# A change to a kernel

A Trainium2 kernel in raw Bass for eight cores. Each change is traced through the code before it is run; then its result is given, and at the end why.

## The inputs

From the reference program:

~~~python
D_MODEL = 1024
BATCH = 1
SEQ = 2048
DEPTH = 1
CONV_WIDTH = D_MODEL
CONV_K = 3
MLA_HEADS = 8
QK_NOPE = 128
QK_ROPE = 64
V_HEAD = 128
Q_LORA = 384
KV_LORA = 256
MLA_WIDTH = MLA_HEADS * V_HEAD
ROPE_THETA = 10000.0
Q_BLOCK = 128
EPS = 1e-6
_SEGMENTS = [CONV_WIDTH, CONV_WIDTH, CONV_WIDTH, CONV_WIDTH,
             Q_LORA, KV_LORA, QK_ROPE, MLA_WIDTH,
             D_MODEL, D_MODEL]
N_IN = int(sum(_SEGMENTS))
SPLIT_POINTS = [int(v) for v in np.cumsum(_SEGMENTS)[:-1]]
kernel_name = "hybrid_conv_mla_gated_merge"
_drawn_inputs = setup_inputs
def setup_inputs(seed: int = 0) -> dict:
    key = jax.random.key(seed)
    ks = jax.random.split(key, 20)
    f32 = jnp.float32
    def w(k, shape, fan_in):
        return jax.random.normal(k, shape, f32) * (fan_in ** -0.5)
    def gain(k, shape):
        return 1.0 + 0.01 * jax.random.normal(k, shape, f32)
    x = jax.random.normal(ks[0], (BATCH, SEQ, D_MODEL), f32)
    c = jax.random.normal(ks[1], (BATCH, D_MODEL), f32)
    positions = jnp.broadcast_to(jnp.arange(SEQ, dtype=jnp.int32)[None, :], (BATCH, SEQ))
    return {
        "x": x,
        "c": c,
        "positions": positions,
        "w_ada": w(ks[2], (DEPTH, D_MODEL, 3 * D_MODEL), D_MODEL) * 0.1,
        "b_ada": 0.01 * jax.random.normal(ks[3], (DEPTH, 3 * D_MODEL), f32),
        "g_pre": gain(ks[4], (DEPTH, D_MODEL)),
        "w_in": w(ks[5], (DEPTH, D_MODEL, N_IN), D_MODEL),
        "conv_w": w(ks[6], (DEPTH, CONV_K, CONV_WIDTH), CONV_K),
        "w_conv_out": w(ks[7], (DEPTH, CONV_WIDTH, D_MODEL), CONV_WIDTH),
        "g_q": gain(ks[8], (DEPTH, Q_LORA)),
        "w_uq": w(ks[9], (DEPTH, Q_LORA, MLA_HEADS * (QK_NOPE + QK_ROPE)), Q_LORA),
        "g_kv": gain(ks[10], (DEPTH, KV_LORA)),
        "w_ukv": w(ks[11], (DEPTH, KV_LORA, MLA_HEADS * (QK_NOPE + V_HEAD)), KV_LORA),
        "w_mla_out": w(ks[12], (DEPTH, MLA_WIDTH, D_MODEL), MLA_WIDTH),
        "w_out": w(ks[13], (DEPTH, D_MODEL, D_MODEL), D_MODEL),
        "g_post": gain(ks[14], (DEPTH, D_MODEL)),
    }
def setup_inputs(seed=0):
    import zlib
    import numpy as np
    out = dict(_drawn_inputs(seed))
    spreads = {}
    factors = {'b_ada': 5.474,
     'g_pre': 8.0,
     'g_q': 22.993,
     'w_uq': 6.15,
     'g_kv': 24.445,
     'w_ukv': 3.416,
     'w_mla_out': 3.444,
     'g_post': 64.0}
    for name, (base, spread) in spreads.items():
        noise = np.random.default_rng([zlib.crc32(name.encode()), seed]).standard_normal(out[name].shape)
        drawn = base * np.exp(spread * noise) if base else spread * noise
        out[name] = __import__('jax').numpy.asarray(drawn.astype(out[name].dtype))
    for name, factor in factors.items():
        out[name] = (out[name] * factor).astype(out[name].dtype)
    return out
~~~

## The kernel

This version passes the check below. Parts that the changes do not touch are left out, as marked.

~~~python
from contextlib import ExitStack
import numpy as np
import concourse.bass as bass
from concourse import mybir
CORES = 8
P = 128
SEQ, D = 2048, 1024
KD = D // P
SB = SEQ // P
RUN = P // CORES
OWN = SB * RUN
TB = OWN // P
CONV_K = 3
PAD = CONV_K - 1
HALO = SB * PAD
EXT = OWN + HALO
EXT_AT = [*range(0, EXT - P, P), EXT - P]
HEADS, NOPE, ROPE, VD = 8, 128, 64, 128
HALF = ROPE // 2
Q_LORA, KV_LORA = 384, 256
KQ, KL = Q_LORA // P, KV_LORA // P
KVW = KV_LORA + ROPE
EPS = 1e-6
ROPE_THETA = 10000.0
SCALE = float((NOPE + ROPE) ** -0.5)
MASKED = -3.0e38
CH = 512
# ... lines 28 to 31 left out
ACT = mybir.ActivationFunctionType
ALU = mybir.AluOpType
AX = mybir.AxisListType
C_BADA = 0
C_GPRE = C_BADA + 3 * KD
C_GQ = C_GPRE + KD
C_CONV = C_GQ + KQ
C_GPOST = C_CONV + CONV_K * KD
C_ROW = C_GPOST + KD
N_CST = C_ROW + 1
ROUND = 12582912.0
def _parts(x, bits, n):
    out = []
    for _ in range(n - 1):
        e = np.floor(np.log2(x))
        step = 2.0 ** (e - bits + 1)
        p = np.floor(x / step) * step
        out.append(float(p))
        x = x - p
    return out + [float(np.float32(x))]
TWO_PI = _parts(2.0 * np.pi, 8, 5)
TURN_STEPS = 2 + 2 * len(TWO_PI)
TAB_STEPS = 2 + 2 * TURN_STEPS + 1
TABLE = SB + TB
RAW = 4
RING, RING_F = 3, 5
RING_START = 6
START = RING + RING_START
AHEAD = 2
UNITS = []
TILES = []
FIRST = KQ + 4
H_GROUPS = [(0, 2), (2, 3), (3, 4), (4, 5), (5, 6), (6, 7), (7, 8)]
H_POOL = 7
BY_POOL = (2, 4)
START_LOW = {3: 0, 6: 1, 7: 2, 10: 3, 11: 4, 12: 5, 14: 6}
START_ROOT = 1
R_AT = 128
ADA_RAW = 7
START_LOADS = [("ada", 0), ("ada", 1), ("ada", 2), ("ada", 3), ("w1", 0), ("ada", 4), ("ada", 5), ("w1", 1), ("ada", 6),
               ("ada", 7), ("w1", 2), ("ada", 8), ("ada", 9), ("w1", 3), ("ada", 10), ("ada", 11), ("w1", 4), ("w1", 5),
               ("ada", 12), ("ada", 13), ("w1", 6), ("ada", 14), ("ada", 15), ("w1", 7), ("w1", 8)]
START_PRODUCTS = [(n, k) for n in range(3) for k in range(4)] + [(n, 4) for n in range(3)] + [(3, k) for k in range(5)] \
    + [(n, 5) for n in range(4)] + [(4, k) for k in range(6)] + [(5, k) for k in range(6)] + [(n, 6) for n in range(6)] \
    + [(6, k) for k in range(7)] + [(n, 7) for n in range(FIRST)]
EXTRA = {}
W_TILES = []
def _unit(kind, i, tile=None):
    if tile is not None and tile not in W_TILES:
        W_TILES.append(tile)
        TILES.append(tile)
    UNITS.append((kind, i, W_TILES.index(tile) if tile is not None else None))
def _plan():
# ... lines 85 to 88 left out
    for i in range(KD):
        for kind in "vcbz":
            _unit(kind, i, ("w1", w1))
            w1 += 1
            if (kind, i) == ("c", 1):
                _unit("qss", 0)
            if kind == "z" and i >= 1:
                TILES.append(("stat", 2 * (i - 1)))
                TILES.append(("stat", 2 * (i - 1) + 1))
    for kind in ("ga", "ya", "zz", "gb"):
        for j in range(KD):
            _unit(kind, j, ("w1", w1))
            w1 += 1
            if kind == "ga":
                TILES.append(("gate", j))
            if kind == "ya" and j < 2:
                TILES.append(("stat", SB - 2 + j))
            if kind == "ya" and j in (5, 6):
                _unit("gg", j - 5)
            if kind == "ga" and j in (1, 4, 7):
                _unit("kvb", j // 3)
    def keys(g):
        for a in (KL, *range(KL)):
            _unit("kt", (g, a))
    def queries(kind, half):
        for tb in range(TB):
            _unit(kind, (tb, half), ("qr", half) if kind == "qr" else None)
    for b in range(SB):
        _unit("kv", b, ("xt", b))
        if 4 <= b < SB - 1:
            EXTRA[len(UNITS) - 1] = [(b // 4 - 1, b % 4)]
        if b in (7, 11, 15):
            keys((b - 7) // 4)
        if b in (3, 7, 11, 15):
            for h in (b // 2 - 1, b // 2):
                _unit("q", h, ("uq", h // 2))
        if b in (6, 9):
            queries("qr", b // 8)
# ... lines 127 to 137 left out
KW_BEHIND = [("w1", 20 + 4 * part) for part in range(KL + 1)]
LAST_GATE = [t for t in W_TILES if t[0] == "w1"][-1]
W_FINAL = len(W_TILES)
# ... lines 141 to 143 left out
UNIT_AT = {(kind, i): n for n, (kind, i, _) in enumerate(UNITS)}
TILE_AT = {t: s for s, t in enumerate(TILES)}
W_AT = {t: j for j, t in enumerate(W_TILES)}
LAST_USE = {}
# ... lines 148 to 150 left out
N_UNITS = len(UNITS)
DEEP = 2 * RAW
DEEP_FROM, DEEP_TO = START + RAW, TILE_AT[("w1", KQ + 5 * KD)]
RAW_PLACE, RAW_TURN, RAW_BEFORE = [], [], []
# ... lines 155 to 163 left out
ROTARY = {}
# ... lines 165 to 167 left out
def tile_width(t):
    kind = t[0]
    if kind in ("uq", "qr"):
        return 2 * Q_LORA
    return 1024
def latent_columns(i):
    n = ROPE if i == KL else P
    return slice(i * P, i * P + n), slice(i * D, i * D + KD * n), n
OL_PAIRS = [[], [0], [1], [2, 3]]
OL_EARLY = SB - 2
F_EARLY = 2
A_UNITS = [[0, 1, 2, 3], [4, 5], [6, 7]] + [[b] for b in range(8, SB)]
EXP_AHEAD = 2
CHUNKS, GROUPS = [], []
# ... lines 182 to 191 left out
CHUNK_N, BANK_USE = {}, {}
# ... lines 193 to 198 left out
SCORE_USES = list(_uses)
SEGMENTS = {}
BLOCK_END = {}
# ... lines 202 to 207 left out
GROUP_N = {}
# ... lines 209 to 211 left out
GROUP_END = [max(s for (u, i, _), s in SEGMENTS.items() if GROUP_N[u, i] == n) for n in range(len(GROUP_N))]
# ... lines 213 to 233 left out
STEPS = attention_steps()
TURNS = {s[0:1] + s[1:]: n for n, s in enumerate(x for x in STEPS if x[0] in ("turn", "out"))}
P_LAST = {}
# ... lines 237 to 239 left out
def build(nc, xo, xtok, pos, cst, crow, gkv, invf, hmask, wada, xall, xt, w1, kvw, uq, qr, uk, uv, mo, wo, out):
    with ExitStack() as ctx:
        sem = lambda name: ctx.enter_context(nc.semaphore(name))
        sems = lambda name, n: [sem(f"{name}{i}") for i in range(n)]
        psum = ctx.enter_context(nc.psum_tensor("psum", [P, 8, CH], F32))
        base = (nc.sbuf_base + 63) // 64 * 64
        def at(name, kib, shape, dt=F32):
            return nc.alloc_sbuf_tensor_at(name, [P] + list(shape), dt, offset=base + int(kib * 1024))
        ones = at("ones", 0, [P])
        ident = at("ident", 0.5, [P])
        ident_b = at("ident_b", 1, [P], BF16)
        mask_b = at("mask_b", 1.25, [P], BF16)
        consts = at("consts", 1.5, [N_CST])
        ada = at("ada", 1.8125, [3 * KD])
        a_col = at("a_col", 1.90625, [KD])
        g_col = at("g_col", 1.9375, [KD])
        scale_b = at("scale_b", 2.78125, [KD])
        x_ss = at("x_ss", 1.96875, [SB])
        r_tok = at("r_tok", 2.03125, [SB])
        st_t = at("st_t", 2.09375, [3, SB])
        kv_ss = at("kv_ss", 2.28125, [SB])
        kv_t = at("kv_t", 2.34375, [4, SB])
        o_ss = at("o_ss", 2.59375, [TB, 2])
        o_t = at("o_t", 2.625, [TB, 4])
        half_mask = at("half_mask", 2.65625, [HALO])
        cos_t = at("cos_t", 2.8125, [TABLE, HALF])
        sin_t = at("sin_t", 5.0625, [TABLE, HALF])
        gkv_row = at("gkv_row", 7.3125, [KV_LORA])
        kv_bias = at("kv_bias", 8.3125, [KVW])
        gg = at("gg", 9.5625, [D])
        row_max = at("row_max", 7.3125, [SB, 4])
        row_sum = at("row_sum", 7.5625, [SB, 4])
# ... lines 272 to 275 left out
        R = 13.5625
# ... lines 277 to 317 left out
        lat = at("lat", R + 20, [8, KVW])
# ... lines 319 to 329 left out
        qt_hi = at("qt_hi", R, [KL, SB, HEADS, RUN], F32R)
        qt_lo = at("qt_lo", R + 16, [KL, SB, HEADS, RUN], F32R)
# ... lines 332 to 379 left out
        m_a_d = nc.dram_tensor("m_a_d", (P, KD, OWN), F32)
        zgate_d = nc.dram_tensor("zgate_d", (P, KD, OWN), F32)
        gate_b_d = nc.dram_tensor("gate_b_d", (P, KD, OWN), F32)
# ... lines 383 to 426 left out
        p_full = sem("p_full")
        p_free = sems("p_free", 8)
        u_act = sem("u_act")
# ... lines 430 to 439 left out
        lt_step = sem("lt_step")
        lt_root = sem("lt_root")
        lat_n = sem("lat_n")
# ... lines 443 to 472 left out
        blk = ctx.enter_context(nc.Block())
        def bank(n):
            return psum[:, n % 8, :]
        def wait_free(eng, n):
            eng.wait_ge(p_free[n % 8], n // 8 + 1)
        def free(ins, n):
            ins.then_inc(p_free[n % 8], 1)
        def unit(*key):
            return UNIT_AT[key]
        def w_split(j):
            if RING <= j < START:
                return start_hi[j - RING], start_lo[j - RING]
            if j < W_FINAL:
                slot = j if j < RING else (j - RING_START) % RING
                return w_hi[:, slot, :], w_lo[:, slot, :]
            f = j - W_FINAL
            return f_hi[:, f % RING_F, :], f_lo[:, f % RING_F, :]
        def w_buffer_free(eng, j):
# ... lines 491 to 493 left out
            if j < W_FINAL:
                before = j - RING if j >= START + RING else j - START
                eng.wait_ge(p_full, LAST_USE[before] + 1)
            elif f < 0:
                eng.wait_ge(s_full, len(CHUNK_N))
# ... lines 499 to 504 left out
        def raw_tile(s):
            place = RAW_PLACE[s]
            return raw_a[:, place, :] if place < RAW else raw_b[:, place - RAW, :]
        def tile_in(eng, t):
            if t[0] == "ada":
                eng.wait_ge(ada_in[t[1] % ADA_RAW], 16 * (t[1] // ADA_RAW + 1))
                return ada_raw[t[1] % ADA_RAW][:]
            s = TILE_AT[t]
            eng.wait_ge(raw_in[RAW_PLACE[s]], 16 * (RAW_TURN[s] + 1))
            return raw_tile(s)[:, 0:tile_width(t)]
        def stop_at(n):
            for m in range(n, -1, -1):
                if UNITS[m][2] is not None:
                    j = min(UNITS[m][2] + AHEAD, W_FINAL - 1)
                    if n < FIRST:
                        j = START + min(n, 1)
                    return TILE_AT[W_TILES[j]]
        ACT_UNITS = {}
        for n, (kind, i, _) in enumerate(UNITS):
# ... lines 524 to 526 left out
        def _(sp):
            def load_ada(i):
                if i >= ADA_RAW:
                    before = i - ADA_RAW
                    by_pool = sum(m <= before for m in BY_POOL)
                    if before in BY_POOL:
                        sp.wait_ge(prod_ready, by_pool)
                    else:
                        sp.wait_ge(ada_done, before + 1 - by_pool)
                sp.dma_start(ada_raw[i % ADA_RAW][:], wada[i]).then_inc(ada_in[i % ADA_RAW], 16)
            source = {"gate": wada, "stat": xall, "w1": w1, "xt": xt, "uq": uq, "qr": qr,
                      "uk": uk, "uv": uv, "mo": mo, "wo": wo}
            def load(s):
                kind, i = t = TILES[s]
                if RAW_PLACE[s] >= RAW and RAW_BEFORE[s] is None:
                    for j in (RING, RING + 1):
                        sp.wait_ge(p_full, LAST_USE[j] + 1)
                if RAW_BEFORE[s] is not None:
                    before = TILES[RAW_BEFORE[s]]
# ... lines 546 to 563 left out
            sp.dma_start(inv_f[:], invf.to_broadcast([P, HALF])).then_inc(pos_in, 16)
            sp.dma_start(gkv_row[:], gkv.to_broadcast([P, KV_LORA])).then_inc(pos_in, 16)
            for s, t in enumerate(TILES):
                if s < START:
# ... lines 568 to 574 left out
                if t == LAST_GATE:
                    for j in range(KD):
                        wait_free(sp, unit("ya", j))
                        wait_free(sp, unit("zz", j))
                    sp.dma_start(m_a_d.ap(), m_a[:]).then_inc(ma_out, 16)
                    sp.dma_start(zgate_d.ap(), zgate[:]).then_inc(zg_out, 16)
                if t == ("xt", 4):
                    for j in range(KD):
                        wait_free(sp, unit("gb", j))
                    sp.dma_start(gate_b_d.ap(), gate_b[:]).then_inc(gb_out, 16)
                if t == ("mo", 0):
                    sp.wait_ge(p_full, unit("q", HEADS - 1) + 1)
                    sp.wait_ge(zg_out, 16)
                    sp.dma_start(zgate2[:], zgate_d.ap()).then_inc(zg_in, 16)
# ... lines 589 to 602 left out
            sp.wait_ge(out_done, 16 * 2 * TB)
        def subtract(eng, out_, x, hi):
            return eng.tensor_tensor(out_, x, hi.bitcast(F32), ALU.subtract)
        def latents(heads, late):
            blocks = slice(OL_EARLY, SB) if late else slice(0, OL_EARLY)
            cols = slice(blocks.start * RUN, blocks.stop * RUN)
            return (o_lat[:, :, heads, blocks].rearrange("p a h b r -> p a h (b r)"),
                    ol_hi[:, :, heads, cols], ol_lo[:, :, heads, cols])
        def latents_low(eng, heads, part, signal):
            x, hi, lo = latents(heads, part == HEADS // 2)
            eng.wait_ge(ol_hi_r, part + 1)
            subtract(eng, lo, x, hi).then_inc(signal, 1)
        def two_heads(pair):
            return slice(2 * pair, 2 * pair + 2)
        @blk.gpsimd
        def _(pool):
            pool.memset(ones[:], 1.0).then_inc(ready, 1)
            pool.memset(ident[:], 0.0).then_inc(ready, 1)
            pool.memset(ident_b[:], 0.0).then_inc(ready, 1)
            pool.wait_ge(ready, 3)
# ... lines 623 to 651 left out
            def key_turn(g):
# ... lines 653 to 659 left out
                for b in range(4):
                    wait_free(pool, unit("kv", 4 * g + b))
                if g >= 1:
                    pool.wait_ge(key_turned, g)
# ... lines 664 to 668 left out
                if g >= 2:
                    pool.wait_ge(p_full, unit("kt", (g - 2, KL)) + 1)
                for d in range(2):
                    pool.tensor_tensor(k_rope[:, g % 2, :, d * ROPE:d * ROPE + HALF], rt_k[:, 0], rt_k[:, 1], ALU.subtract)
# ... lines 673 to 675 left out
            def product_of(m):
                x = tile_in(pool, ("ada", BY_POOL[m]))
                if m >= 1:
                    pool.wait_ge(ada_act, m)
                pool.tensor_tensor(product[:], x, c_row[:], ALU.mult).then_inc(prod_ready, 1)
            def h_low(k):
                pool.wait_ge(hhi_ready, k + 1)
                subtract(pool, h_lo[:, k, :], h_f[:, k, :], h_hi[:, k, :]).then_inc(hlo_p, 1)
            pool.wait_ge(crow_in, 16)
            product_of(0)
# ... lines 686 to 695 left out
        def _(act):
# ... lines 697 to 701 left out
            def prepare(t):
                kind, i = t
                if kind == "stat":
                    x = tile_in(act, t)
                    if i >= 1:
                        act.wait_ge(stat_done, i)
                    act.activation(junk_a[:], x, ACT.Square, accum_out=x_ss[:, i:i + 1]).then_inc(stat_done, 1)
                elif t in W_AT:
                    j = W_AT[t]
                    x = tile_in(act, t)
                    w_buffer_free(act, j)
                    act.activation(w_split(j)[0][:, 0:tile_width(t)], x, ACT.Copy).then_inc(whi, 1)
            def product_sum(m):
                act.wait_ge(prod_ready, m + 1)
                column = BY_POOL[m] // 2 + KD * (BY_POOL[m] % 2)
                act.activation(product[:], product[:], ACT.Copy, accum_out=ada[:, column:column + 1]).then_inc(ada_act, 1)
            def h_block(k):
                g = [g for g, (first, end) in enumerate(H_GROUPS) if first <= k < end][0]
                act.wait_ge(col_step, 2 * g + 3)
                act.wait_ge(xr_ready, 1 + k // (KD // 2))
                for dst in (h_hi, h_f):
                    ins = act.activation(dst[:, k, :], h_f[:, k, :], ACT.Identity, bias=ada[:, k:k + 1],
                                         scale=a_col[:, k:k + 1])
                ins.then_inc(hhi_ready, 1)
# ... lines 726 to 735 left out
            h_block(3)
            for k in range(4, KD):
                prepare(W_TILES[k - 1])
                if k == KD - 1:
                    prepare(W_TILES[FIRST])
                h_block(k)
            for j in range(FIRST + 1, START):
                prepare(W_TILES[j])
            def y_high(i):
                act.wait_ge(y_ready, i + 1)
                act.activation(y_hi[:, i, :], y_t[:, i % 2, :], ACT.Copy).then_inc(yhi_r, 1)
            def key_extra(g, s):
                if s == 1:
                    act.wait_ge(lt_step, 5 * g + 1)
                    act.activation(kv_t[:, 1, 4 * g:4 * g + 4], kv_t[:, 0, 4 * g:4 * g + 4], ACT.Sqrt).then_inc(lt_root, 1)
                if s == 2:
                    four = slice(4 * (g % 2), 4 * (g % 2) + 4)
                    act.wait_ge(lat_n, 4 * g + 4)
                    act.activation(kn_hi[:, 4 * g:4 * g + 4, :], lat[:, four, 0:KV_LORA], ACT.Copy).then_inc(kn_hi_r, 1)
            place = START
            for n, (kind, i, _) in enumerate(UNITS):
                while place <= stop_at(n - 1 if n == unit("kv", SB - 1) else n):
                    prepare(TILES[place])
                    place += 1
                if kind == "qlat":
                    act.wait_ge(p_full, n + 1)
                    act.activation(q_lat[:, i, :], bank(n)[:, 0:OWN], ACT.Copy)
                    free(act.activation(q_sq[:, i, :], bank(n)[:, 0:OWN], ACT.Square), n)
                elif kind == "v":
                    if i == 2:
                        act.wait_ge(qs_step, 1)
                        act.activation(r_q[:, 1, :], r_q[:, 0, :], ACT.Sqrt).then_inc(qs_root, 1)
                    act.wait_ge(p_full, n + 1)
                    if i >= 2:
                        wait_free(act, unit("c", i - 2))
                    act.activation(v_t[:, i % 2, 0:OWN], bank(n)[:, 0:OWN], ACT.Copy).then_inc(u_act, 1)
                    if i == 3:
                        for k in range(KQ):
                            act.wait_ge(qn_f, k + 1)
                            act.activation(qn_hi[:, k, :], q_lat[:, k, :], ACT.Copy).then_inc(qn_hi_r, 1)
                elif kind == "c" and i == KD - 1:
                    act.wait_ge(tab_step, TAB_STEPS)
                    act.activation(s_half[:], ang[:], ACT.Sin, scale=0.5).then_inc(tab_sin, 1)
                    act.activation(sin_t[:], ang[:], ACT.Sin).then_inc(tab_sin, 1)
                elif kind == "b" and i >= 1:
                    y_high(i - 1)
                elif kind in ("z", "zz"):
                    act.wait_ge(p_full, n + 1)
                    if kind == "zz" and i < 2:
                        wait_free(act, unit("z", KD - 2 + i))
                    elif i >= 2:
                        wait_free(act, unit(kind, i - 2))
                    if kind == "z" and i >= 2:
                        act.wait_ge(y_ready, i - 1)
                    act.activation(sg_t[:, i % 2, :], bank(n)[:, 0:OWN], ACT.Sigmoid).then_inc(u_act, 1)
                elif kind in ("ga", "gb"):
                    if kind == "ga" and i == 2:
                        y_high(KD - 1)
                    act.wait_ge(p_full, n + 1)
                    dst = gate_a if kind == "ga" else gate_b
                    free(act.activation(dst[:, i, :], bank(n)[:, 0:OWN], ACT.Sigmoid), n)
                elif kind == "gg":
                    act.wait_ge(p_full, n + 1)
                    free(act.activation(gg[:, i * CH:(i + 1) * CH], bank(n), ACT.Copy), n)
                elif kind == "kvb":
                    cols, _, width = latent_columns(i)
                    act.wait_ge(p_full, n + 1)
                    free(act.activation(kv_bias[:, cols], bank(n)[:, 0:width], ACT.Copy), n)
                elif kind == "kv":
                    if i == 0:
                        act.wait_ge(st_step, 1)
                        act.activation(st_t[:, 1, :], st_t[:, 0, :], ACT.Sqrt).then_inc(st_root, 1)
                    wait_free(act, n)
                    if i >= 1:
                        act.wait_ge(lat_sq, i)
                    act.activation(junk_l[:], lat[:, i % 8, 0:KV_LORA], ACT.Square,
                                   accum_out=kv_ss[:, i:i + 1]).then_inc(lat_sq, 1)
                elif kind == "kt":
                    g, a = i
                    cols = slice(g * CH, (g + 1) * CH)
                    dst = kT_hi[:, a, cols] if a < KL else kr_hi[:, cols]
                    act.wait_ge(p_full, n + 1)
                    act.activation(dst, bank(n), ACT.Copy).then_inc(u_act, 1)
                elif kind == "q":
                    act.wait_ge(p_full, n + 1)
                    act.wait_ge(zg_out, 16)
                    act.wait_ge(ma_out, 16)
                    act.activation(qd_hi[:, i, :], bank(n)[:, 0:OWN], ACT.Copy).then_inc(u_act, 1)
                elif kind == "qrt":
                    tb, half = i
                    act.wait_ge(p_full, n + 1)
                    act.wait_ge(gb_out, 16)
                    dst = qr_s[:, 8 * tb:8 * tb + 8, 4 * half:4 * half + 4, :].rearrange("p b h r -> p h b r")
                    src = bank(n).rearrange("p (h b r) -> p h b r", h=4, b=8)
                    for h in range(4):
                        ins = act.activation(dst[:, h], src[:, h], ACT.Copy)
                    ins.then_inc(u_act, 1)
                elif kind == "qt":
                    h, a = i
                    act.wait_ge(p_full, n + 1)
                    if i == (0, 0):
                        act.wait_ge(gb_out, 16)
                    act.activation(qt_hi[:, a, :, h, :], bank(n)[:, 0:OWN].rearrange("p (b r) -> p b r", r=RUN),
                                   ACT.Copy).then_inc(u_act, 1)
                if n - 2 >= 0 and UNITS[n - 2][0] == "kvb":
                    part = UNITS[n - 2][1]
                    cols, part_i, _ = latent_columns(part)
                    act.wait_ge(kw_scaled, part + 1)
                    act.activation(kw_hi[:, :, cols], kw_raw[:, part_i].rearrange("p (k n) -> p k n", k=KD),
                                   ACT.Copy).then_inc(kw_hi_r, 1)
                for g, step in EXTRA.get(n, []):
                    key_extra(g, step)
            def exponentials(u, first, end):
                for b, c, s_bank, off, w in CHUNKS[u][first:end]:
                    if c == 0:
                        act.wait_ge(nm_ready, b + 1)
                    if off == 0 and u >= 2:
                        act.wait_ge(t_full, P_LAST[u - 2] + 1)
                    act.activation(probs[:, u % 2, off:off + w], psum[:, s_bank, 0:w], ACT.Exp,
                                   bias=neg_max[:, b:b + 1], scale=SCALE,
                                   accum_out=row_sum[:, b, c:c + 1]).then_inc(s_free[s_bank], 1)
            exponentials(0, 0, len(CHUNKS[0]))
            for what, u, i in STEPS:
                if what == "turn":
# ... lines 860 to 862 left out
                    if g >= 3:
                        act.wait_ge(pv_done, GROUP_END[g - 3] + 1)
                    act.activation(pt_hi[:, g % 3, 0:w], psum[:, 4 + k % 2, 0:w], ACT.Copy).then_inc(pt_hi_r, 1)
                    if len(A_UNITS[u]) == 1:
                        exponentials(u, i + EXP_AHEAD, i + EXP_AHEAD + 1)
                    if u == len(A_UNITS) - 1:
                        act.wait_ge(s_full, len(CHUNK_N))
                        early = TURNS["out", u - 1, OL_EARLY - 1]
                        act.wait_ge(t_free[early % 2], early // 2 + 1)
                        for pair in OL_PAIRS[i]:
                            x, hi, _ = latents(two_heads(pair), False)
                            act.activation(hi, x, ACT.Copy).then_inc(ol_hi_r, 1)
                        if i == HEADS // 2 - 1:
                            for f in range(F_EARLY):
                                prepare(W_TILES[W_FINAL + f])
                elif what == "out":
                    k = TURNS[what, u, i]
                    act.wait_ge(t_full, k + 1)
                    for a in range(KL):
                        ins = act.activation(o_lat[:, a, :, i, :],
                                             psum[:, 4 + k % 2, a * P:(a + 1) * P].rearrange("p (h r) -> p h r", r=RUN),
                                             ACT.Copy)
                    ins.then_inc(t_free[k % 2], 1)
                elif what == "softmax" and u + 1 < len(A_UNITS):
                    exponentials(u + 1, 0, EXP_AHEAD if len(A_UNITS[u + 1]) == 1 else len(CHUNKS[u + 1]))
            act.wait_ge(pv_done, len(SEGMENTS))
            act.wait_ge(t_free[(len(TURNS) - 1) % 2], (len(TURNS) + 1) // 2)
            x, hi, _ = latents(slice(0, HEADS), True)
            act.activation(hi, x, ACT.Copy).then_inc(ol_hi_r, 1)
            for f in range(F_EARLY, 4):
                prepare(W_TILES[W_FINAL + f])
            for h in range(HEADS):
                act.wait_ge(f_free[h % 4], h // 4 + 1)
                act.activation(o_hi[:, h, :], o_g[:, h, :], ACT.Copy).then_inc(og_hi_r, 1)
            prepare(W_TILES[W_FINAL + 4])
            for n in range(KD):
                prepare(W_TILES[W_FINAL + RING_F + n])
                act.wait_ge(m_ready, n + 1)
                act.activation(m_hi[:, n, :], m_a2[:, n, :], ACT.Copy).then_inc(m_hi_r, 1)
            for j in range(W_FINAL + RING_F + KD, len(W_TILES)):
                prepare(W_TILES[j])
# ... lines 904 to 914 left out
        def _(dve):
            def newton(r, root, mean, step, done):
                dve.reciprocal(r, root).then_inc(step, 1)
                dve.wait_ge(step, done + 1)
                dve.scalar_tensor_tensor(out=root, in0=r, scalar=-0.5, in1=r, op0=ALU.mult, op1=ALU.mult).then_inc(step, 1)
                dve.wait_ge(step, done + 2)
                dve.tensor_tensor(root, root, mean, ALU.mult).then_inc(step, 1)
                dve.wait_ge(step, done + 3)
                dve.scalar_tensor_tensor(out=r, in0=root, scalar=1.5, in1=r, op0=ALU.add, op1=ALU.mult).then_inc(step, 1)
                dve.wait_ge(step, done + 4)
# ... lines 925 to 927 left out
            def modulation(t, column, done):
                x = tile_in(dve, t)
                if done >= 1:
                    dve.wait_ge(ada_done if t[0] == "ada" else gate_done, done)
                dve.scalar_tensor_tensor(out=junk[:], in0=x, scalar=1.0, in1=c_row[:], op0=ALU.mult, op1=ALU.mult,
                                         accum_out=ada[:, column:column + 1])\
                   .then_inc(ada_done if t[0] == "ada" else gate_done, 1)
            def prepare(t):
                kind, i = t
                if kind == "gate":
                    modulation(t, 2 * KD + i, i)
                elif t in W_AT:
                    j = W_AT[t]
                    cols = slice(0, tile_width(t))
                    hi, lo = w_split(j)
                    dve.wait_ge(whi, j + 1)
                    subtract(dve, lo[:, cols], raw_tile(TILE_AT[t])[:, cols], hi[:, cols]).then_inc(wlo, 1)
            dve.tensor_scalar(scale_b[:], consts[:, C_BADA + KD:C_BADA + 2 * KD], 1.0, None, ALU.add).then_inc(col_step, 1)
            dve.wait_ge(col_step, 1)
# ... lines 947 to 954 left out
            def h_columns(g):
                first, end = H_GROUPS[g]
                last = 2 * end - 1
                dve.wait_ge(ada_done, last + 1 - sum(i <= last for i in BY_POOL))
                if sum(i <= last for i in BY_POOL):
                    dve.wait_ge(ada_act, sum(i <= last for i in BY_POOL))
                m = slice(first, end)
                dve.tensor_tensor(ada[:, m], ada[:, m], consts[:, C_BADA + first:C_BADA + end], ALU.add)
                dve.tensor_tensor(a_col[:, m], ada[:, KD + first:KD + end], scale_b[:, m], ALU.add).then_inc(col_step, 1)
                dve.wait_ge(col_step, 2 * g + 2)
                dve.tensor_tensor(a_col[:, m], a_col[:, m], consts[:, C_GPRE + first:C_GPRE + end], ALU.mult).then_inc(col_step, 1)
            def normed(half):
                dve.wait_ge(rb_ready, 1)
                rows = slice(half * KD // 2, (half + 1) * KD // 2)
                dve.tensor_tensor(h_f[:, rows, :], h_f[:, rows, :],
                                  psum[:, 7, R_AT:R_AT + EXT].unsqueeze(1).to_broadcast([P, KD // 2, EXT]),
                                  ALU.mult).then_inc(xr_ready, 1)
            def h_low(m):
                dve.wait_ge(hhi_ready, m + 1)
                subtract(dve, h_lo[:, m, :], h_f[:, m, :], h_hi[:, m, :]).then_inc(hlo_d, 1)
            dve.wait_ge(crow_in, 16)
            for i in range(2 * KD):
# ... lines 977 to 996 left out
            h_low(KD - 1)
            for j in range(FIRST, START):
                prepare(W_TILES[j])
            def y_low(i):
                dve.wait_ge(yhi_r, i + 1)
                subtract(dve, y_lo[:, i, :], y_t[:, i % 2, :], y_hi[:, i, :]).then_inc(ylo_r, 1)
            def key_extra(g, s):
                blocks = slice(4 * g, 4 * g + 4)
                four = slice(4 * (g % 2), 4 * (g % 2) + 4)
                if s == 0:
                    dve.wait_ge(lat_sq, 4 * g + 4)
                    dve.tensor_scalar(kv_t[:, 0, blocks], kv_ss[:, blocks], 1.0 / KV_LORA, EPS, ALU.mult, ALU.add).then_inc(lt_step, 1)
                if s == 1:
                    dve.wait_ge(lt_root, g + 1)
                    newton(kv_t[:, 2, blocks], kv_t[:, 1, blocks], kv_t[:, 0, blocks], lt_step, 5 * g + 1)
                    for b in range(4):
                        x = lat[:, 4 * (g % 2) + b, 0:KV_LORA]
                        dve.scalar_tensor_tensor(out=x, in0=x, scalar=kv_t[:, 2, 4 * g + b:4 * g + b + 1],
                                                 in1=gkv_row[:], op0=ALU.mult, op1=ALU.mult).then_inc(lat_n, 1)
                if s == (3 if g < SB // 4 - 2 else 2):
                    dve.wait_ge(kn_hi_r, g + 1)
                    subtract(dve, kn_lo[:, 4 * g:4 * g + 4, :], lat[:, four, 0:KV_LORA],
                             kn_hi[:, 4 * g:4 * g + 4, :]).then_inc(kn_lo_r, 1)
            place = START
            for n, (kind, i, _) in enumerate(UNITS):
                while place <= stop_at(n - 1 if n == unit("kv", SB - 1) else n):
                    prepare(TILES[place])
                    place += 1
                x = bank(n)[:, 0:OWN]
                if kind == "v":
                    if i == 6:
                        for k in range(KD):
                            ins = dve.tensor_scalar(b_bc[:, k, :], ones[:], ada[:, k:k + 1], None, ALU.mult)
                        ins.then_inc(bb_ready, 1)
# ... lines 1031 to 1037 left out
                    if i == 4:
                        for k in range(KQ):
                            dve.wait_ge(qn_hi_r, k + 1)
                            subtract(dve, qn_lo[:, k, :], q_lat[:, k, :], qn_hi[:, k, :]).then_inc(qn_lo_r, 1)
                    if i >= 2:
                        wait_free(dve, unit("c", i - 2))
                    dve.wait_ge(u_act, ACT_UNITS[n])
                    free(dve.tensor_tensor(v_t[:, i % 2, OWN:EXT], bank(n)[:, OWN:EXT], half_mask[:], ALU.mult), n)
                elif kind == "c":
                    dve.wait_ge(p_full, n + 1)
                    wait_free(dve, unit("v", i))
                    if i >= 1:
                        dve.wait_ge(cv_step, 3 * i)
# ... lines 1051 to 1065 left out
                elif kind == "b":
                    dve.wait_ge(p_full, n + 1)
                    dve.wait_ge(cv_step, 3 * i + 3)
                    free(dve.tensor_tensor(cv_t[:, i % 2, :], x, cv_t[:, i % 2, :], ALU.mult), n)
                    if i >= 1:
                        y_low(i - 1)
                elif kind == "z":
                    dve.wait_ge(u_act, ACT_UNITS[n])
                    if i >= 2:
                        dve.wait_ge(ylo_r, i - 1)
                    free(dve.tensor_tensor(y_t[:, i % 2, :], x, sg_t[:, i % 2, :], ALU.mult), n)
                    wait_free(dve, n)
                    wait_free(dve, unit("b", i))
                    dve.tensor_tensor(y_t[:, i % 2, :], y_t[:, i % 2, :], cv_t[:, i % 2, :], ALU.mult).then_inc(y_ready, 1)
                    if i == KD - 1:
# ... lines 1081 to 1090 left out
                elif kind == "ya":
                    if i == 3:
# ... lines 1093 to 1100 left out
                        ins.then_inc(diag_ready, 1)
                    dve.wait_ge(p_full, n + 1)
                    wait_free(dve, unit("ga", i))
                    free(dve.tensor_tensor(m_a[:, i, :], x, gate_a[:, i, :], ALU.mult), n)
                elif kind == "zz":
                    dve.wait_ge(u_act, ACT_UNITS[n])
                    free(dve.tensor_tensor(zgate[:, i, :], x, sg_t[:, i % 2, :], ALU.mult), n)
                elif kind == "kvb":
                    _, part_i, width = latent_columns(i)
                    dve.wait_ge(p_full, n + 1)
                    for k in range(KD):
                        cols = kw_raw[:, part_i][:, k * width:(k + 1) * width]
# ... lines 1113 to 1117 left out
                elif kind == "qss":
                    dve.wait_ge(p_full, n + 1)
                    free(dve.tensor_scalar(r_q[:, 0, :], x, 1.0 / Q_LORA, EPS, ALU.mult, ALU.add), n)
                    wait_free(dve, n)
                    dve.sem_inc(qs_step, 1)
                elif kind == "kv":
                    if i == 0:
                        dve.wait_ge(st_root, 1)
                        newton(r_tok[:], st_t[:, 1, :], st_t[:, 0, :], st_step, 1)
                        for j in range(KL + 1):
                            wait_free(dve, unit("kvb", j))
                        wait_free(dve, unit("zz", KD - 1))
                    if i >= 8 and i % 4 == 0:
                        dve.wait_ge(kn_lo_r, i // 4 - 1)
                        dve.wait_ge(kr_step, i // 4 - 1)
                    dve.wait_ge(p_full, n + 1)
                    free(dve.scalar_tensor_tensor(out=lat[:, i % 8, :], in0=bank(n)[:, 0:KVW], scalar=r_tok[:, i:i + 1],
                                                  in1=kv_bias[:], op0=ALU.mult, op1=ALU.add), n)
                elif kind == "kt":
                    g, a = i
                    cols = slice(g * CH, (g + 1) * CH)
                    hi, lo = (kT_hi[:, a, cols], kT_lo[:, a, cols]) if a < KL else (kr_hi[:, cols], kr_lo[:, cols])
                    dve.wait_ge(u_act, ACT_UNITS[n])
                    free(subtract(dve, lo, bank(n), hi), n)
                elif kind == "q":
                    dve.wait_ge(u_act, ACT_UNITS[n])
                    free(subtract(dve, qd_lo[:, i, :], x, qd_hi[:, i, :]), n)
                elif kind == "qr":
# ... lines 1146 to 1148 left out
                    c, s_ = (t[:, SB + tb, :].unsqueeze(1).to_broadcast([P, 4, HALF]) for t in (cos_t, sin_t))
                    dve.wait_ge(p_full, n + 1)
                    dve.wait_ge(rotated, ROTARY[i])
                    dve.tensor_tensor(rt[:, 0], q1, c, ALU.mult)
# ... lines 1153 to 1156 left out
                    if half:
                        dve.wait_ge(p_full, unit("qrt", (tb, 0)) + 1)
                    for d in range(2):
                        dve.tensor_tensor(q_rope[tb][:, :, d * ROPE:d * ROPE + HALF], rt[:, 0], rt[:, 1], ALU.subtract)
                        ins = dve.tensor_tensor(q_rope[tb][:, :, d * ROPE + HALF:(d + 1) * ROPE], rt[:, 2], rt[:, 3], ALU.add)
                    ins.then_inc(rotated, 1)
                elif kind == "qrt":
                    tb, half = i
                    dve.wait_ge(u_act, ACT_UNITS[n])
                    rows = slice(ROPE, P)
                    src = bank(n).rearrange("p (h b r) -> p h b r", h=4, b=8)
                    dst = qr_s[:, 8 * tb:8 * tb + 8, 4 * half:4 * half + 4, :].rearrange("p b h r -> p h b r")
                    for h in range(4):
                        ins = subtract(dve, dst[rows, h], src[rows, h], dst[rows, h])
                    free(ins, n)
                elif kind == "qt":
                    h, a = i
                    dve.wait_ge(u_act, ACT_UNITS[n])
                    if i in ((0, 0), (HEADS // 2, 1)):
                        groups = SB // 4 - 1 + a
                        dve.wait_ge(kn_lo_r, groups)
                        dve.wait_ge(kr_step, groups)
                    free(subtract(dve, qt_lo[:, a, :, h, :], x.rearrange("p (b r) -> p b r", r=RUN), qt_hi[:, a, :, h, :]), n)
                if n >= 3 and UNITS[n - 3][0] == "kvb":
                    part_n = UNITS[n - 3][1]
                    cols, part_i, _ = latent_columns(part_n)
                    dve.wait_ge(kw_hi_r, part_n + 1)
                    subtract(dve, kw_lo[:, :, cols], kw_raw[:, part_i].rearrange("p (k n) -> p k n", k=KD),
                             kw_hi[:, :, cols]).then_inc(kw_lo_r, 1)
                for g, step in EXTRA.get(n, []):
                    key_extra(g, step)
            maxima = [0]
            def row_maximum(u, i):
                b, c, s_bank, _, w = CHUNKS[u][i]
                dve.wait_ge(s_full, CHUNK_N[b, c] + 1)
                dve.tensor_reduce(row_max[:, b, c:c + 1], psum[:, s_bank, 0:w], AX.X, ALU.max).then_inc(mx_step, 1)
                maxima[0] += 1
                if c < b // 4:
# ... lines 1195 to 1216 left out
            for what, u, i in STEPS:
                if what == "scores":
                    row_maximum(u + 1, i)
                elif what == "turn":
                    k, g = TURNS[what, u, i], GROUP_N[u, i]
                    w = P * len(GROUPS[u][i])
                    dve.wait_ge(pt_hi_r, g + 1)
                    subtract(dve, pt_lo[:, g % 3, 0:w], psum[:, 4 + k % 2, 0:w], pt_hi[:, g % 3, 0:w]).then_inc(t_free[k % 2], 1)
                    if u == len(A_UNITS) - 1:
                        for pair in OL_PAIRS[i]:
# ... lines 1227 to 1231 left out
            def gated_low(h):
                dve.wait_ge(og_hi_r, h + 1)
                subtract(dve, o_lo[:, h, :], o_g[:, h, :], o_hi[:, h, :]).then_inc(og_lo_r, 1)
            def gated(h):
                dve.wait_ge(f_full, h + 1)
                if h == 0:
                    dve.wait_ge(zg_in, 16)
                dve.tensor_tensor(o_g[:, h, :], psum[:, h % 4, 0:OWN], zgate2[:, h, :], ALU.mult).then_inc(f_free[h % 4], 1)
# ... lines 1240 to 1251 left out
            def merged_low(n):
                dve.wait_ge(m_hi_r, n + 1)
                subtract(dve, m_lo[:, n, :], m_a2[:, n, :], m_hi[:, n, :]).then_inc(m_lo_r, 1)
            for n in range(KD):
                prepare(W_TILES[W_FINAL + RING_F + n])
# ... lines 1257 to 1271 left out
                def gained(f):
                    half = slice(f * CH, (f + 1) * CH)
                    dve.wait_ge(o_sq_r, 2 * tb + f + 1)
                    dve.tensor_tensor(o_fin[:, tb, half], psum[:, 2 * tb + f, :], gg[:, half], ALU.mult).then_inc(o_gained, 1)
# ... lines 1276 to 1291 left out
        def _(pe):
            def passes(out_, a, b, start, stop):
                pe.matmul(out_, a[0], b[1], start=start, stop=False)
                pe.matmul(out_, a[1], b[0], start=False, stop=False)
                return pe.matmul(out_, a[0], b[0], start=False, stop=stop)
# ... lines 1297 to 1308 left out
            def split_ready(j):
                pe.wait_ge(wlo, j + 1)
            def columns(pair, k, n=P):
                return tuple(x[:, k * n:(k + 1) * n] for x in pair)
            for n, k in START_PRODUCTS:
# ... lines 1314 to 1322 left out
                if k == KD - 1:
                    ins.then_inc(p_full, 1)
            for n, (kind, i, j) in enumerate(UNITS):
                if n < FIRST:
# ... lines 1327 to 1329 left out
                if j is not None:
                    split_ready(j)
                    w = w_split(j)
                o = bank(n)
                if kind in ("v", "c", "b", "z", "ga", "zz", "gb"):
                    width = EXT if kind in "vc" else OWN
                    for k in range(KD):
                        ins = passes(o[:, 0:width], columns(w, k), (h_hi[:, k, 0:width], h_lo[:, k, 0:width]),
                                     k == 0, k == KD - 1)
                elif kind == "ya":
                    for k in range(KD):
                        if i == 0:
                            pe.wait_ge(ylo_r, k + 1)
                        ins = passes(o[:, 0:OWN], columns(w, k), (y_hi[:, k, :], y_lo[:, k, :]), k == 0, k == KD - 1)
                elif kind == "qss":
                    for k in range(KQ):
                        wait_free(pe, unit("qlat", k))
                        ins = pe.matmul(o[:, 0:OWN], ones[:], q_sq[:, k, :], start=k == 0, stop=k == KQ - 1)
                elif kind == "gg":
                    pe.wait_ge(diag_ready, 3)
                    for k in range(4):
                        ins = pe.matmul(o[:, k * P:(k + 1) * P], ones[:], diag[:, 4 * i + k, :], start=True, stop=True,
                                        skip_group_check=True)
                elif kind == "kvb":
                    _, part_i, width = latent_columns(i)
                    x = kw_raw[:, part_i]
                    pe.wait_ge(kw_in, 16 * (KL + 1))
                    pe.wait_ge(bb_ready, 1)
                    for k in range(KD):
                        ins = pe.matmul(o[:, 0:width], b_bc[:, k, :], x[:, k * width:(k + 1) * width], start=k == 0,
                                        stop=k == KD - 1)
                elif kind == "kv":
                    if i == 0:
                        pe.wait_ge(kw_lo_r, KL + 1)
                    for k in range(KD):
                        ins = passes(o[:, 0:KVW], columns(w, k), (kw_hi[:, k, :], kw_lo[:, k, :]), k == 0, k == KD - 1)
                elif kind == "kt":
                    g, a = i
                    if a < KL:
                        pe.wait_ge(lat_n, 4 * g + 4)
                    else:
                        pe.wait_ge(key_turned, g + 1)
# ... lines 1372 to 1391 left out
                elif kind == "qt":
                    h, a = i
                    wait_free(pe, unit("q", h))
                    ins = passes(o[:, 0:OWN], columns(w, KL * (h % 4) + a), (qd_hi[:, h, :], qd_lo[:, h, :]), True, True)
                ins.then_inc(p_full, 1)
            for n in range(N_UNITS - 8, N_UNITS):
                wait_free(pe, n)
# ... lines 1399 to 1490 left out
def kernel(x, c, positions, w_ada, b_ada, g_pre, w_in, conv_w, w_conv_out, g_q, w_uq, g_kv, w_ukv,
# ... lines 1492 to 1496 left out
    def cols(v, n):
        return _np.ascontiguousarray(v.reshape(n, P).T)
    def tiles(w):
        k, n = w.shape
        return w.reshape(k // P, P, n // P, P).transpose(2, 1, 0, 3).reshape(n // P, P, k)
# ... lines 1502 to 1539 left out
        at = _np.concatenate([own, _np.maximum(halo, 0)])
# ... lines 1541 to 1553 left out
    for name, a in maps[0].items():
        args[name] = nc.dram_tensor(f"in_{name}", a.shape, _mybir.dt.from_np(a.dtype), kind="ExternalInput").ap()
    out = nc.dram_tensor("out", (TB, P, D), F32, kind="ExternalOutput").ap()
# ... lines 1557 to 1561 left out
~~~

## The check

Each version is built for the chip and then run in the instruction-level simulator with its race detector on. The run must end, and the outputs must be finite and agree with the reference within bounds. A version can fail by a data race, a semaphore race, a deadlock, NaN or inf, wrong values, a read of memory that it has not written, or a refusal by the build. The simulator fills memory that was never written with NaN and refuses most reads of bytes that still belong to an earlier tile.

## Change 1, to the kernel above

~~~diff
--- before.py
+++ after.py
@@ -107,6 +107,8 @@
                 _unit("gg", j - 5)
             if kind == "ga" and j in (1, 4, 7):
                 _unit("kvb", j // 3)
+            if (kind, j) == ("gb", 0):
+                _unit("gain", 0)
     def keys(g):
         for a in (KL, *range(KL)):
             _unit("kt", (g, a))
@@ -253,6 +255,7 @@
         ada = at("ada", 1.8125, [3 * KD])
         a_col = at("a_col", 1.90625, [KD])
         g_col = at("g_col", 1.9375, [KD])
+        k_gain = at("k_gain", 9.5, [KL])
         scale_b = at("scale_b", 2.78125, [KD])
         x_ss = at("x_ss", 1.96875, [SB])
         r_tok = at("r_tok", 2.03125, [SB])
@@ -748,6 +751,10 @@
                 if s == 1:
                     act.wait_ge(lt_step, 5 * g + 1)
                     act.activation(kv_t[:, 1, 4 * g:4 * g + 4], kv_t[:, 0, 4 * g:4 * g + 4], ACT.Sqrt).then_inc(lt_root, 1)
+                    act.wait_ge(lt_step, 5 * g + 5)
+                    for b in range(4):
+                        x = lat[:, 4 * (g % 2) + b, 0:KV_LORA]
+                        act.activation(x, x, ACT.Copy, scale=kv_t[:, 2, 4 * g + b:4 * g + b + 1]).then_inc(lat_n, 1)
                 if s == 2:
                     four = slice(4 * (g % 2), 4 * (g % 2) + 4)
                     act.wait_ge(lat_n, 4 * g + 4)
@@ -794,6 +801,10 @@
                     act.wait_ge(p_full, n + 1)
                     dst = gate_a if kind == "ga" else gate_b
                     free(act.activation(dst[:, i, :], bank(n)[:, 0:OWN], ACT.Sigmoid), n)
+                elif kind == "gain":
+                    act.wait_ge(p_full, n + 1)
+                    free(act.activation(k_gain[:], bank(n)[:, 0:KL * P].rearrange("p (a n) -> p a n", a=KL)[:, :, 0],
+                                        ACT.Copy), n)
                 elif kind == "gg":
                     act.wait_ge(p_full, n + 1)
                     free(act.activation(gg[:, i * CH:(i + 1) * CH], bank(n), ACT.Copy), n)
@@ -835,8 +846,9 @@
                     act.wait_ge(p_full, n + 1)
                     if i == (0, 0):
                         act.wait_ge(gb_out, 16)
+                        wait_free(act, unit("gain", 0))
                     act.activation(qt_hi[:, a, :, h, :], bank(n)[:, 0:OWN].rearrange("p (b r) -> p b r", r=RUN),
-                                   ACT.Copy).then_inc(u_act, 1)
+                                   ACT.Copy, scale=k_gain[:, a:a + 1]).then_inc(u_act, 1)
                 if n - 2 >= 0 and UNITS[n - 2][0] == "kvb":
                     part = UNITS[n - 2][1]
                     cols, part_i, _ = latent_columns(part)
@@ -881,7 +893,7 @@
                     for a in range(KL):
                         ins = act.activation(o_lat[:, a, :, i, :],
                                              psum[:, 4 + k % 2, a * P:(a + 1) * P].rearrange("p (h r) -> p h r", r=RUN),
-                                             ACT.Copy)
+                                             ACT.Copy, scale=k_gain[:, a:a + 1])
                     ins.then_inc(t_free[k % 2], 1)
                 elif what == "softmax" and u + 1 < len(A_UNITS):
                     exponentials(u + 1, 0, EXP_AHEAD if len(A_UNITS[u + 1]) == 1 else len(CHUNKS[u + 1]))
@@ -1009,10 +1021,6 @@
                 if s == 1:
                     dve.wait_ge(lt_root, g + 1)
                     newton(kv_t[:, 2, blocks], kv_t[:, 1, blocks], kv_t[:, 0, blocks], lt_step, 5 * g + 1)
-                    for b in range(4):
-                        x = lat[:, 4 * (g % 2) + b, 0:KV_LORA]
-                        dve.scalar_tensor_tensor(out=x, in0=x, scalar=kv_t[:, 2, 4 * g + b:4 * g + b + 1],
-                                                 in1=gkv_row[:], op0=ALU.mult, op1=ALU.mult).then_inc(lat_n, 1)
                 if s == (3 if g < SB // 4 - 2 else 2):
                     dve.wait_ge(kn_hi_r, g + 1)
                     subtract(dve, kn_lo[:, 4 * g:4 * g + 4, :], lat[:, four, 0:KV_LORA],
@@ -1176,7 +1184,9 @@
                         groups = SB // 4 - 1 + a
                         dve.wait_ge(kn_lo_r, groups)
                         dve.wait_ge(kr_step, groups)
-                    free(subtract(dve, qt_lo[:, a, :, h, :], x.rearrange("p (b r) -> p b r", r=RUN), qt_hi[:, a, :, h, :]), n)
+                    free(dve.scalar_tensor_tensor(out=qt_lo[:, a, :, h, :], in0=x.rearrange("p (b r) -> p b r", r=RUN),
+                                                  scalar=k_gain[:, a:a + 1], in1=qt_hi[:, a, :, h, :].bitcast(F32),
+                                                  op0=ALU.mult, op1=ALU.subtract), n)
                 if n >= 3 and UNITS[n - 3][0] == "kvb":
                     part_n = UNITS[n - 3][1]
                     cols, part_i, _ = latent_columns(part_n)
@@ -1345,6 +1355,9 @@
                     for k in range(KQ):
                         wait_free(pe, unit("qlat", k))
                         ins = pe.matmul(o[:, 0:OWN], ones[:], q_sq[:, k, :], start=k == 0, stop=k == KQ - 1)
+                elif kind == "gain":
+                    for a in range(KL):
+                        ins = pe.transpose(o[:, a * P:(a + 1) * P], gkv_row[:, a * P:(a + 1) * P], ident[:])
                 elif kind == "gg":
                     pe.wait_ge(diag_ready, 3)
                     for k in range(4):
~~~

### Trace

1. Hunks in order.
 - `_plan`: one new unit `("gain", 0)` after `("gb", 0)`, with no weight tile.
 - `build`: `k_gain = at("k_gain", 9.5, [KL])`, 8 bytes per partition.
 - ACT `key_extra` s == 1: waits `lt_step` for `5 * g + 5`, then scales four `lat` blocks in place and increments `lat_n`.
 - ACT unit `gain`: copies two strided PSUM columns to `k_gain`, then frees the bank.
 - ACT `qt`: waits for the gain bank; `qt_hi` takes `scale=k_gain[:, a:a + 1]`.
 - ACT `out`: `o_lat` takes the same scale.
 - DVE `key_extra`: loses the four multiplications by `gkv_row` with their `lat_n` increments.
 - DVE `qt`: the subtract becomes `scalar_tensor_tensor`.
 - PE unit `gain`: two transposes of `gkv_row` halves.

2. Unit insertion. Call the gain unit m. `gb1` to `gb7` are m+1 to m+7, and `kv0` is m+8, on the same bank as gain. `UNIT_AT`, `LAST_USE` and `EXTRA` are keyed from the list, and W tile order is unchanged. `stop_at` steps back over units whose tile is None. The `n - 2` and `n - 3` tests look for `kvb` and do not count gain. `ACT_UNITS` is filled in lines left out; gain increments only `p_free`, which fits a list of the kinds that increment `u_act`. Nothing printed breaks on the shift.

3. PE gain. `gkv_row[:, a*P:(a+1)*P]` is [128, 128], every row equal because the DMA broadcasts it. Its transpose has out[p, n] = gkv[a*128+p] for every n. Outputs occupy columns 0 to 127 and 128 to 255 of one bank, 1 KiB of 2 KiB. The second transpose may clear the written bits of the bank, but the Trainium skill says only bits are cleared and the data stays, and nothing accumulates here. Both operands are fp32 in SBUF. The rearranged read `[:, :, 0]` is [P, 2], matching `k_gain`. Is `gkv_row` landed? Its load increments `pos_in`; the waits on `pos_in` are in parts left out. PE by this point has passed many banks freed by DVE and ACT, which use the position tables earlier, so an order is plausible but not shown.

4. ACT `key_extra`, g = 0. DVE s == 0 brings `lt_step` to 1. ACT takes the root after `lt_step` >= 1 and increments `lt_root`. DVE newton adds four increments, to 5. ACT waits for 5*0+5 = 5. For g = 3 the base is 15, the first step 16, newton ends at 20, and the wait is 20. Could this deadlock? ACT increments `lt_root` before its new wait, and DVE needs only that plus ACT work up to the same unit, which is already issued. No cycle.

5. The `lat` hazards. ACT overwrites `lat[:, four, 0:256]`. DVE wrote it and `wait_free(act, n)` covered each block. The earlier Square reads are covered through `lat_sq` >= 4g+4 on DVE, then `lt_step`. Later readers wait on `lat_n` >= 4g+4: ACT for `kn_hi`, and PE for `kt`. DVE reads for `kn_lo` after `kn_hi_r`. Block reuse at i = 8 or 12 waits on `kn_lo_r`. The pool turns the rope columns, which are disjoint. Four increments per group are preserved. This place closes.

6. Algebra. Keys lose the gain on the latent index. `qt_hi` and `qt_lo` have the latent index on partitions, so `k_gain[:, a]` restores it in the scores. The values lose it too, and `o_lat[:, a]`, also with latents on partitions, gets it back. `qt_lo` = x*gain - hi, with PSUM in0 and SBUF in1: one tensor input from PSUM, as the Trainium skill's PSUM page requires. `k_gain` is a [P, 1] fp32 scalar from partition 0. DVE reads it after `u_act`, which ACT raises after its own wait on the gain bank. The intended algebra is right.

7. Placement of `k_gain`. Is 9.5 KiB free? `gkv_row` is 7.3125 + 1 KiB = 8.3125. `kv_bias = at("kv_bias", 8.3125, [KVW])`: KVW = 256 + 64 = 320 floats = 1280 bytes = 1.25 KiB, so it ends at 9.5625, where `gg` begins. In bytes: `kv_bias` covers 8512 to 9791, and `k_gain` covers 9728 to 9735. They overlap. The offset is 1216 bytes, so `k_gain` is `kv_bias` columns 304 and 305. Overlapping allocations in themselves are not refused here: `row_max` at 7.3125 already lies on `gkv_row`.

8. Are the lifetimes disjoint? `kv_bias[:, 256:320]` is written by `kvb` unit 2, placed at `ga` 7. Gain comes after all of `ya`, `zz` and `gb0`, so it writes over columns 304 and 305 afterwards. The reader is DVE at each `kv` unit: `in1=kv_bias[:]`, all 320 columns, for i = 0, 7 and 15 alike. All sixteen come after gain, and nothing rewrites those columns. So each kv block adds g_kv[p] and g_kv[128+p] instead of the bias there.

9. Is that a race instead? `kv0` also waits for `st_root`, which ACT increments after issuing gain, and its product shares gain's bank. PE's wait before reusing a bank is among lines left out, but `wait_free` by bank turn is the scheme, and it puts ACT's completed gain write before the matmul that `p_full` announces. The earlier `kvb` write by ACT is separated by its own bank being freed and reused, since `ya`, `zz` and more than eight units intervene. The accesses appear ordered, so the overlap gives a defined wrong value.

10. Size. Columns 304 and 305 are rope components 48 and 49 of the shared key. The gains are about 24.4 each (factor 24.445), while the true bias is a shift times `w_in`, of order a tenth to one. Key components themselves are around 8, from g_pre of 8. The offset is rotated by position at a frequency near 0.01 rad per token, so over 2048 tokens it does not cancel in the softmax. The queries are of order 140 (23 times 6.15). The score shift is about 140*24*0.072, some 240 per component. The non-rope scores have a spread of several thousands, so the softmax is nearly one-hot, and a shift of hundreds changes the selected key for a share of rows. Each change swaps a whole value vector. All quantities stay finite.

11. Remaining operands: `ACT.Copy` with a [P, 1] scale; the ScalarE page allows per-partition scale operands. `k_gain` itself must survive until the last `out`; allocations in lines left out near 8 to 9.5 KiB cannot be judged.

12. Weighing. The certain fault is the overlap of step 7 with the live `kv_bias`, on every schedule. A missing order of PE against the `gkv_row` load is only possible. The forecast is finite wrong outputs, from rope key bias columns 304 and 305 replaced by gains.

Verdict before the run: it gives wrong values (chance of passing: 5 in 100).

### Result

The version read memory that it had not written, or went out of bounds.

~~~text
RuntimeError: Attempt to read data for sbuf tensor kv_bias_70 (id: 27) accessed memory that's potentially conflicting with
  - k_gain_57 (line 249, 
~~~

## Trying a fix

Step 7 found it: the message names kv_bias as read and k_gain as conflicting; its tail after "line 249," is cut. A repair must place k_gain's 8 bytes outside live tensors: consts ends at byte 1808, ada starts at 1856, so 1.78125 KiB, byte 1824, fits.

~~~diff
--- before.py
+++ after.py
@@ -256,5 +256,5 @@
         a_col = at("a_col", 1.90625, [KD])
         g_col = at("g_col", 1.9375, [KD])
-        k_gain = at("k_gain", 9.5, [KL])
+        k_gain = at("k_gain", 1.78125, [KL])
         scale_b = at("scale_b", 2.78125, [KD])
         x_ss = at("x_ss", 1.96875, [SB])
~~~

The gains then occupy bytes 1824 to 1831, between the 68 columns of consts and ada, so every kv unit reads its own bias and the gains last until the final out step. A left-out allocation might use the gap, and later faults may have been hidden: the order of the gkv_row load before the transposes, the unit shift, or the scaled Copy. The printed waits and counts support a pass. Chance of passing: 83 in 100.

The patched version passed the check.

The run confirms that the refused read is gone and that the waits and counts of the change hold in the simulator; the patched version was not run on a chip. The patch cures the fault: `kv_bias` keeps all its columns, and no wait or part of the change is given up. That no left-out allocation uses bytes 1824 to 1831 was a guess from printed lines; the pass shows no conflict there, not that the gap is unallocated.

## Why change 1 failed

The deciding rule is in the stated check: most reads of bytes that still belong to another tensor are refused, and the message shows that the read of `kv_bias` is one of them. Here the gain unit writes `k_gain` after the last write of `kv_bias`, so the `kv` units' reads are refused even if waits order them after that write. Before the change no printed tensor lay on `kv_bias`, which ends exactly where `gg` begins, so the `kv` units read what the `kvb` units wrote. By the code, a chip would add two gains as the bias of rope columns 48 and 49, so its keys would be wrong (not run).

The trace in hindsight. Step 7 found the overlap and step 8 the live reader, but step 8 then let the read finish: "So each kv block adds g_kv[p] and g_kv[128+p] instead of the bias there." It assumed that the simulator returns the overwritten bytes. Step 9's conclusion that "the overlap gives a defined wrong value" and step 12's forecast of "finite wrong outputs" rest on the same assumption and fail with it for this check: ordering the accesses does not lift the refusal.

Step 7's remark on `row_max` and `gkv_row` shows only that an overlapping allocation builds. Under this change the printed `gkv_row` read is the early transpose, before `row_max` is used, so that pair says nothing of a live overlap.

The arithmetic of steps 7 and 8 recounts correctly. Step 10's score estimate describes a run that never gets that far (not run). The possible missing order on the `gkv_row` load from step 3 is the same in the patched version, and the check reported none there.

To carry over. When a change places a new tensor at a fixed offset, add up its neighbours in bytes. If it lands on a tensor read later without a rewrite, forecast the simulator's refusal of that read, as of most such reads, before any wrong value.
